# A change to a kernel

A Trainium2 kernel in raw Bass. Each change is traced through the code before it is run; then its result is given, and at the end why.

## The inputs

From the reference program:

~~~python
D_MODEL = 2048
BATCH = 1
SEQ = 256
DEPTH = 1
N_HEADS = 16
HEAD_DIM = 128
D_ATTN = N_HEADS * HEAD_DIM
MOBA_BLOCK = 256
MOBA_TOPK = 3
Q_CHUNK = 16
ROPE_THETA = 500000.0
ROT_DIM = HEAD_DIM // 4
D_RNN = 2048
N_RNN_BLOCKS = 16
RNN_BLOCK = D_RNN // N_RNN_BLOCKS
CONV_WIDTH = 4
LRU_C = 8.0
MEM_LEN = 256
MEM_HEADS = 4
MEM_HEAD_DIM = 128
D_MEM = MEM_HEADS * MEM_HEAD_DIM
D_FF = -(-8 * D_MODEL // (3 * 256)) * 256
IN_WIDTH = 2 * D_RNN + 3 * D_ATTN + 2 * D_MODEL
RMS_EPS = 1e-6
NEG_INF = -1e30
kernel_name = "hawk_moba_gated_hybrid"
_drawn_inputs = setup_inputs
def setup_inputs(seed: int = 0) -> dict:
    key = jax.random.key(seed)
    ks = jax.random.split(key, 32)
    f32 = jnp.float32
    def nrm(k, shape, fan_in):
        return jax.random.normal(k, shape, f32) * (fan_in ** -0.5)
    def gain(k, shape):
        return 1.0 + 0.02 * jax.random.normal(k, shape, f32)
    def bias(k, shape):
        return 0.01 * jax.random.normal(k, shape, f32)
    L = DEPTH
    x = jax.random.normal(ks[0], (BATCH, SEQ, D_MODEL), f32)
    mem = jax.random.normal(ks[1], (BATCH, MEM_LEN, D_MODEL), f32)
    offset = jax.random.randint(ks[2], (BATCH, 1), 0, 1024, dtype=jnp.int32)
    positions = (offset + jnp.arange(SEQ, dtype=jnp.int32)[None, :]).astype(jnp.int32)
    a_init = jax.random.uniform(ks[3], (L, D_RNN), f32, 0.9, 0.999)
    lru_lambda = jnp.log(a_init) - jnp.log1p(-a_init)
    return {
        "x": x,
        "mem": mem,
        "positions": positions,
        "norm_mix_g": gain(ks[4], (L, D_MODEL)),
        "w_in": nrm(ks[5], (L, D_MODEL, IN_WIDTH), D_MODEL),
        "conv_w": nrm(ks[6], (L, CONV_WIDTH, D_RNN), CONV_WIDTH),
        "conv_b": bias(ks[7], (L, D_RNN)),
        "lru_w_a": nrm(ks[8], (L, N_RNN_BLOCKS, RNN_BLOCK, RNN_BLOCK), RNN_BLOCK),
        "lru_b_a": bias(ks[9], (L, D_RNN)),
        "lru_w_i": nrm(ks[10], (L, N_RNN_BLOCKS, RNN_BLOCK, RNN_BLOCK), RNN_BLOCK),
        "lru_b_i": bias(ks[11], (L, D_RNN)),
        "lru_lambda": lru_lambda,
        "w_rnn_proj": nrm(ks[12], (L, D_RNN, D_MODEL), D_RNN),
        "w_attn_proj": nrm(ks[13], (L, D_ATTN, D_MODEL), D_ATTN),
        "w_mix_out": nrm(ks[14], (L, D_MODEL, D_MODEL), D_MODEL),
        "norm_xq_g": gain(ks[15], (L, D_MODEL)),
        "norm_mem_g": gain(ks[16], (L, D_MODEL)),
        "w_xq": nrm(ks[17], (L, D_MODEL, D_MEM), D_MODEL),
        "w_xkv": nrm(ks[18], (L, D_MODEL, 2 * D_MEM), D_MODEL),
        "w_xo": nrm(ks[19], (L, D_MEM, D_MODEL), D_MEM),
        "norm_ffn_g": gain(ks[20], (L, D_MODEL)),
        "w_ffn_gate": nrm(ks[21], (L, D_MODEL, D_FF), D_MODEL),
        "w_ffn_up": nrm(ks[22], (L, D_MODEL, D_FF), D_MODEL),
        "w_ffn_down": nrm(ks[23], (L, D_FF, D_MODEL), D_FF),
        "norm_final_g": gain(ks[24], (D_MODEL,)),
    }
def setup_inputs(seed=0):
    import zlib
    import numpy as np
    out = dict(_drawn_inputs(seed))
    spreads = {}
    factors = {'norm_mix_g': 7.397,
     'conv_b': 7.219,
     'lru_b_a': 8.0,
     'lru_b_i': 8.0,
     'norm_xq_g': 8.0,
     'norm_mem_g': 8.0,
     'norm_ffn_g': 16.387,
     'norm_final_g': 8.076}
    for name, (base, spread) in spreads.items():
        noise = np.random.default_rng([zlib.crc32(name.encode()), seed]).standard_normal(out[name].shape)
        drawn = base * np.exp(spread * noise) if base else spread * noise
        out[name] = __import__('jax').numpy.asarray(drawn.astype(out[name].dtype))
    for name, factor in factors.items():
        out[name] = (out[name] * factor).astype(out[name].dtype)
    return out
~~~

## The kernel

This version passes the check below. Parts that the changes do not touch are left out, as marked.

~~~python
import numpy as np
import concourse.bass as bass
from concourse import mybir
from contextlib import ExitStack
F32 = mybir.dt.float32
F32R = mybir.dt.float32r
I32 = mybir.dt.int32
ALU = mybir.AluOpType
ACT = mybir.ActivationFunctionType
AX = mybir.AxisListType.X
P = 128
SEQ, D, F, MEM = 256, 2048, 5632, 256
TT = SEQ // P
GW = 512
KG = D // GW
NB = GW // P
KT = D // P
R = 4
LEAD = R
CK = 2
CG = KT // CK
WARM_UP = 4
EPS = 1e-6
ATT_SCALE = float(P) ** -0.5
FA, FB = 6, 5
ROT = 16
IN_COLS = {"xr": 0, "yr": D, "q": 2 * D, "k": 3 * D, "v": 4 * D, "g_rnn": 5 * D, "g_attn": 6 * D}
GELU_C = 0.7978845608028654
TWO_PI = 6.283185307179586
MAGIC = 12582912.0
PI_PARTS = [6.25, 0.03125, 0.0019340515136718750]
PI_PARTS.append(TWO_PI - sum(PI_PARTS))
GROUPS = []
# ... lines 34 to 44 left out
UP_PLAN = "O0 O1 W3 O2 O4 W5 O6 O7".split()
RNN_PLANS = {0: "T0+1 O3 W2 O5 W4 O6 O7".split(), 2: "O0 O1 W2 O3 O5 W4 O6 O7".split()}
KEY_PLAN = "O0 O1 W3 O2 O4 W5 O6 O7".split()
FIRST_UP_PLAN = "O0 O1 O2 O4 W3 O5 O6 O7".split()
DOWN_PLAN = {("a", 0): "O0 O1 O3 W2 O5 O7 W4 O8 W6 O9 O10 O11".split(),
# ... lines 50 to 52 left out
R_SUMS = [int(_step[1:]) for _step in RNN_PLANS[0] if _step[0] == "W"]
K_SUMS = [int(_step[1:]) for _step in KEY_PLAN if _step[0] == "W"]
X_SUMS = [int(_step[1:]) for _step in UP_PLAN if _step[0] == "W"]
F_SUMS = {_part: sorted({int(_step[1:]) for (_of, _j), _plan in DOWN_PLAN.items() if _of == _part for _step in _plan if _step[0] == "W"})
          for _part in ("a", "b")}
N0, GI, END, KIND, STEPS = {}, {}, {}, {}, {}
def steps_of(plan):
    steps = []
    for step in plan:
        if step[0] == "T":
            kps = [int(kp) for kp in step[1:].split("+")]
            steps += [("O", kp, half) for half in range(2) for kp in kps]
            continue
        kp = int(step[1:])
        steps += [("O", kp, 0), ("O", kp, 1)] if step[0] == "O" else [("A", kp, 0), ("B", kp, 1), ("C", kp, None), ("D", kp, None)]
    return steps
PLACED = []
# ... lines 70 to 95 left out
CHUNKS = _n
OPENING = [(_name, _c) for _c in range(CG) for _name in ("g_rnn", "xr")]
END["g_rnn", 0] = len(OPENING) - 1
LOADED = [_n for _n in range(CHUNKS) if KIND.get(_n) not in ("C", "D")]
LOAD_OF = {_n: _load for _load, _n in enumerate(LOADED)}
SUMMED = {_kind: sorted(_n for _n in KIND if KIND[_n] == _kind) for _kind in "CD"}
SUM_OF = {_n: _w + 1 for _kind in "CD" for _w, _n in enumerate(SUMMED[_kind])}
FIRST_SUM = {_first: next((_kp for _kind, _kp, _ in _steps if _kind == "A"), None) for _first, _steps in STEPS.items()}
def last_sum(first):
    kinds = [kind for kind, _, _ in STEPS[first]]
    return len(kinds) - 1 - kinds[::-1].index("D") if "D" in kinds else None
LAST_HALVES = [slice(D - GW, D - GW // 2), slice(D - GW // 2, D)]
OUT_PARTS = [slice(0, GW), slice(GW, D - GW), slice(D - GW, D)]
CW, CB, BA, BI, LAM = 0, 4, 5, 6, 7
def build(nc, dram):
    ctx = ExitStack()
    with ctx:
        sems = {}
        def sem(name):
            if name not in sems:
                sems[name] = ctx.enter_context(nc.semaphore(name))
            return sems[name]
        K1 = 1024
        total = 207 * K1
        ctx.enter_context(nc.sbuf_tensor("arena", [P, total], mybir.dt.uint8))
        arena = nc.sbuf_base - total
        top = [0]
        def region(size):
            top[0] += size
            assert top[0] <= total
            return arena + top[0] - size
        def at(name, offset, shape, dt=F32):
            return nc.alloc_sbuf_tensor_at(name, [P] + shape, dt, offset=offset)
        def new(name, shape, dt=F32):
            size = 4 * int(np.prod(shape))
            return at(name, region((size + 31) // 32 * 32), shape, dt)
# ... lines 132 to 136 left out
        U, V, G, S = region(32 * K1), region(32 * K1), region(16 * K1), region(16 * K1)
# ... lines 138 to 166 left out
        fold = at("fold", S, [2, TT, GW])
# ... lines 168 to 171 left out
        STAGE = [region(4 * K1), region(4 * K1)]
        ks_hi = at("x_sums_hi", STAGE[0], [2, 4, P], F32R)
        xs_lo = at("x2_sums_lo", STAGE[1], [2, 4, P], F32R)
        stage = [at(f"stage{n}", STAGE[n], [TT, GW]) for n in range(2)]
        silu = stage[0]
        LW = region(8 * K1)
# ... lines 178 to 180 left out
        PAD = region(4 * NB * (4 + SEQ))
# ... lines 182 to 200 left out
        pw, ones, warm = new("minus_half", [TT]), new("ones", [1]), new("unused", [1])
        ss = {n: new("ss_" + n, [TT, KG]) for n in ("x1", "x2")}
        ss["x3"] = new("ss_x3", [TT, KG + 1])
        ss.update({n: new("ss_" + n, [TT]) for n in ("x", "mem")})
        var = {n: new("var_" + n, [TT]) for n in ss}
        rstd = {n: new("rstd_" + n, [TT]) for n in ss}
        hrstd = {n: new("hrstd_" + n, [TT]) for n in ss}
        base = new("var_base", [TT])
        mem_parts = new("mem_parts", [TT, 2])
        silu_scale = new("silu_scale", [TT])
        smax, nmax = new("smax", [TT, NB]), new("nmax", [TT, NB])
        psum_, rsum = new("prob_sum", [TT, NB]), new("prob_rsum", [TT, NB])
        gps = [ctx.enter_context(nc.psum_tensor(f"group{p}", [P, TT, GW], F32)) for p in range(2)]
        side = [ctx.enter_context(nc.psum_tensor(f"side{p}", [P, NB, SEQ], F32)) for p in range(2)]
        P7, P6, P1, Q5 = [side[i // 2][:, 2 * (i % 2):2 * (i % 2) + 2, :].rearrange("p a b -> p (a b)") for i in range(4)]
        raw_full = [sem(f"raw_full{s}") for s in range(R)]
        hi_ready = [sem(f"hi_ready{s}") for s in range(R)]
        w_ready = [sem(f"w_ready{s}") for s in range(R)]
        w_used = [sem(f"w_used{s}") for s in range(R)]
        taken = [sem(f"taken{p}") for p in range(2)]
        START = 1
        def slot_of(n):
            return n % R, n // R
        def fold_of(first):
            return kq_fold if first[0] == "k" else fold
        def raw_of(n):
            return LOAD_OF[n] % R, LOAD_OF[n] // R
        def buf_of(g):
            return g % 2, g // 2
        def wait_product(engine, end):
            s, used = slot_of(end - 1)
            engine.wait_ge(w_used[s], START + used + 1)
        def wait_taken(engine, g):
            p, before = buf_of(g)
            engine.wait_ge(taken[p], START + before + 1)
# ... lines 236 to 238 left out
            def load(n, w, row, col):
                s, _ = raw_of(n)
                if LOAD_OF[n] >= R:
                    earlier, used = slot_of(LOADED[LOAD_OF[n] - R])
                    sync.wait_ge(w_ready[earlier], START + used + 1)
                sync.dma_start(raw[:, s], w[row:row + CK * P, col:col + GW].rearrange("(k p) n -> p k n", p=P)).then_inc(raw_full[s], 16)
            def group(n, w, col, rows_=KT, row0=0):
                for c in range(rows_ // CK):
                    load(n + c, w, row0 + c * CK * P, col)
            def pair(first, ws, row0, cols):
                for c, (_, kp, half) in enumerate(STEPS[first]):
                    if half is not None:
                        load(N0[first] + c, ws[half], row0 + kp * CK * P, cols[half])
            def x_pair(c):
                sync.dma_start(xT_in[:, c * CK:(c + 1) * CK, :], dram["x_T"][:, c * CK:(c + 1) * CK, :]).then_inc(sem(f"xT_loaded{c}"), 16)
            w_in = dram["w_in"]
            def in_group(name, j):
                group(N0[name, j], w_in, IN_COLS[name] + j * GW)
# ... lines 257 to 304 left out
        def _(pool):
            G_ = nc.gpsimd
# ... lines 307 to 310 left out
            def then(inst):
                chain[0] += 1
                inst.then_inc(sem("pool_chain"), 1)
                pool.wait_ge(sem("pool_chain"), chain[0])
            def root_of(name):
                pool.wait_ge(sem("var_" + name), 1)
                G_.tensor_tensor(rstd[name][:, :], var[name][:, :], pw[:, :], ALU.pow).then_inc(sem("rstd_" + name), 1)
            def rstd_of_mean(name, value):
                pool.wait_ge(sem(name + "_mean"), value)
                then(G_.tensor_scalar(var[name][:, :], ss[name][:, :], EPS, None, ALU.add))
                then(G_.tensor_tensor(rstd[name][:, :], var[name][:, :], pw[:, :], ALU.pow))
                G_.tensor_scalar(hrstd[name][:, :], rstd[name][:, :], 0.5, None, ALU.mult).then_inc(sem("rstd_" + name), 1)
            def block_params(j):
                if j >= 2:
                    pool.wait_ge(sem("rnn_lo"), j - 1)
                G_.tensor_copy(pj[j % 2][:, 0:BA + 1, :], params[:, 0:BA + 1, j * NB:(j + 1) * NB])
                for row, src in ((BI, half_bi), (LAM, neg_sp4)):
                    last = G_.tensor_copy(pj[j % 2][:, row, :], src[:, j * NB:(j + 1) * NB])
                last.then_inc(sem("pj_ready"), 1)
# ... lines 330 to 351 left out
            then(G_.tensor_tensor(rstd["mem"][:, :], var["mem"][:, :], pw[:, :], ALU.pow))
            G_.tensor_scalar(hrstd["mem"][:, :], rstd["mem"][:, :], 0.5, None, ALU.mult).then_inc(sem("rstd_mem"), 1)
            for j in range(KG):
                cols = slice(j * GW, (j + 1) * GW)
# ... lines 356 to 364 left out
            for tt in range(TT):
                pool.wait_ge(sem("var_x3"), tt + 1)
                G_.tensor_tensor(rstd["x3"][:, tt:tt + 1], var["x3"][:, tt:tt + 1], pw[:, 0:1], ALU.pow).then_inc(sem("rstd_x3"), 1)
        @block.tensor
        def _(pe):
            for signal in w_used:
                pe.sem_inc(signal, START)
            def products(out, h, l, s, k, start, stop):
                nc.tensor.matmul(out, h, whi[:, s, k, :], start=start, stop=False)
                nc.tensor.matmul(out, h, wlo[:, s, k, :], start=False, stop=False)
                return nc.tensor.matmul(out, l, whi[:, s, k, :], start=False, stop=stop)
            def gemm_of(stage, j, xh, xl, tiles=KT, last=None):
                p, before = buf_of(GI[stage, j])
                for c in range(tiles // CK if last is None else last):
# ... lines 379 to 425 left out
            def transpose(src, dst, done):
                for k in range(NB):
                    for tt in range(TT):
                        last = nc.tensor.transpose(dst[:, k, tt * P:(tt + 1) * P], src[:, tt, k * P:(k + 1) * P], ident)
                last.then_inc(sem(done), 1)
            def yr_T(j):
                wait_taken(pe, GI["yr", j])
                pe.wait_ge(sem("r_z"), j + 1)
                transpose(rtok, side[0], "yr_T")
# ... lines 435 to 558 left out
            def merge_T(j):
                pe.wait_ge(sem("merged"), j + 1)
                transpose(stage[j % 2], side[j % 2], "merged_T")
            def res_T(name, g, j):
                wait_taken(pe, g)
                transpose(xres[:, :, j * GW:(j + 1) * GW], side[j % 2], name + "_T")
# ... lines 565 to 643 left out
            def inner_T(i):
                pe.wait_ge(sem("inner_tok"), i)
                transpose(stage[0], side[0], "inner_T")
            sums_made, inners = 3, 0
# ... lines 648 to 698 left out
        def _(act):
            def splits(n, count):
                for c in range(count):
                    yield c
                    m = n + c + LEAD
                    if m < CHUNKS:
                        s, used = slot_of(m)
                        if m in LOAD_OF:
                            r, turn = raw_of(m)
                            src = raw[:, r]
                            act.wait_ge(raw_full[r], 16 * (turn + 1))
                        else:
                            src = w_sums[:, "CD".index(KIND[m])]
                            act.wait_ge(sem("sum_" + KIND[m]), SUM_OF[m])
                        ks = slice(1, 2) if KIND.get(m) == "B" else slice(0, CK)
                        act.wait_ge(w_used[s], START + used)
                        nc.scalar.activation(whi[:, s, ks], src[:, ks], ACT.Copy).then_inc(hi_ready[s], 1)
            def evac(g, end, dst, scale, func):
                p, _ = buf_of(g)
                wait_product(act, end)
                for tt in range(TT):
                    last = nc.scalar.activation(dst[tt], gps[p][:, tt, :], func, scale=scale[:, tt:tt + 1])
                last.then_inc(taken[p], 1)
            def toks(x):
                return [x[:, tt, :] for tt in range(TT)]
            def copy(dst, src, ready, value, done):
                act.wait_ge(sem(ready), value)
                nc.scalar.activation(dst, src, ACT.Copy).then_inc(sem(done), 1)
            def gained_hi(src, gain, dst_hi, j, ready, value, done, signal_after=()):
                act.wait_ge(sem(ready), value)
                for b in range(NB):
                    kt = j * NB + b
                    last = nc.scalar.activation(dst_hi[:, kt, :], src[:, b, :], ACT.Copy, scale=gains[:, gain, kt:kt + 1])
                    if b == NB - 1 or b in signal_after:
                        last.then_inc(sem(done), 1)
            made = [0, 0]
            def sums_hi(dst, src):
                made[1] += 1
                act.wait_ge(sem("sums"), made[1])
                nc.scalar.activation(dst, src, ACT.Copy).then_inc(sem("sums_hi"), 1)
            def first_fold(first, c):
                if last_sum(first) is not None and c == last_sum(first) + 1:
                    wait_product(act, N0[first] + c)
                    nc.scalar.activation(fold_of(first)[:, 0, 0, :], P1, ACT.Copy).then_inc(sem("fold_copied"), 1)
            squared = [0]
            def squares(src, name, j):
                if squared[0]:
                    act.wait_ge(sem("squared"), squared[0])
                for tt in range(TT):
                    last = nc.scalar.activation(junk[:, tt, :], src[:, tt, j * GW:(j + 1) * GW], ACT.Square, accum_out=ss[name][:, tt, j:j + 1])
                last.then_inc(sem("squared"), 1)
                squared[0] += 1
            def first_hi(s):
                act.wait_ge(raw_full[s], 16)
                nc.scalar.activation(whi[:, s], raw[:, s], ACT.Copy).then_inc(hi_ready[s], 1)
            def x_hi(c):
                act.wait_ge(sem(f"xT_loaded{c}"), 16)
                for kt in range(c * CK, (c + 1) * CK):
                    last = nc.scalar.activation(xhi[:, kt, :], xT_in[:, kt, :], ACT.Copy, scale=gains[:, 0, kt:kt + 1])
                last.then_inc(sem("x_hi"), 1)
# ... lines 759 to 766 left out
            for k, (loaded, value, done) in enumerate(((sem("first_loaded"), 32, sem("first_hi")), (raw_full[0], 16, hi_ready[0]))):
                act.wait_ge(loaded, value)
                if k == 1:
                    act.wait_ge(sem("xT_loaded0"), 16)
                nc.scalar.activation(xhi[:, k, :], xT_in[:, k, :], ACT.Copy, scale=gains[:, 0, k:k + 1]).then_inc(sem("x_hi"), 1)
                nc.scalar.activation(whi[:, 0, k, :], raw[:, 0, k, :], ACT.Copy).then_inc(done, 1)
            for n in range(1, R):
# ... lines 774 to 776 left out
            def x_square(quarter):
                q = slice(quarter * NB, (quarter + 1) * NB)
                nc.scalar.activation(x_sq[:, q, :], xT_in[:, q, :], ACT.Square).then_inc(sem("x_squared"), 1)
            def evac_in(stage, j, dst, scale, func):
                evac(GI[stage, j], END[stage, j], dst, scale, func)
            def rnn_tail(c, j):
# ... lines 783 to 795 left out
                if c == 3:
                    act.wait_ge(sem("one_less_a2"), j + 1)
                    nc.scalar.activation(root[:, :, :], root[:, :, :], ACT.Sqrt, scale=-0.25).then_inc(sem("root"), 1)
                if c == 4:
                    act.wait_ge(sem("gelu_arg"), j + 1)
                    nc.scalar.activation(gelu[:, :, :], gelu[:, :, :], ACT.Tanh, scale=GELU_C * 0.044715).then_inc(sem("gelu_tanh"), 1)
                if c == 6:
                    act.wait_ge(sem("rnn_val"), j + 1)
                    nc.scalar.activation(vhi[:, j * NB:(j + 1) * NB, :], yT[:, :, :], ACT.Copy, scale=0.5).then_inc(sem("rnn_hi"), 1)
            for j in range(KG):
                for c in splits(N0["g_rnn", j], CG):
# ... lines 807 to 817 left out
                for c in splits(N0["xr", j], CG):
# ... lines 819 to 824 left out
                    if j == 0 and c == 5:
                        act.wait_ge(sem("x_sums"), 1)
                        nc.scalar.activation(ss["x"][:, :], side[1][:, 0, 0:TT], ACT.Copy, scale=1.0 / D).then_inc(sem("x_mean"), 1)
                    if c == (7 if j == 0 else 0):
                        if j == 0:
                            act.wait_ge(sem("rstd_x"), 1)
                        evac_in("g_rnn", j, [gated[:, tt, j * GW:(j + 1) * GW] for tt in range(TT)], hrstd["x"], ACT.Tanh)
                for c in splits(N0["yr", j], CG):
# ... lines 833 to 854 left out
                    if c == 7:
# ... lines 856 to 858 left out
                        act.wait_ge(sem("r_abs"), j + 1)
                        nc.scalar.activation(rgate[:, :, :], rgate[:, :, :], ACT.Tanh, scale=0.5).then_inc(sem("r_tanh"), 1)
            for c in splits(N0["k", 0], CG):
                rnn_tail(c, KG - 1)
            for q in range(0, KG, 2):
                first = ("rnn_out", q)
                for c in splits(N0[first], len(STEPS[first])):
# ... lines 866 to 868 left out
                    if q == 2 and c == 0:
                        act.wait_ge(sem("angles"), 1)
                        nc.scalar.activation(rope[:, 2], rope[:, 0], ACT.Sin)
                        nc.scalar.activation(rope[:, 3], rope[:, 0], ACT.Sin, scale=0.5).then_inc(sem("sines"), 1)
            def mem_squares(part):
                act.wait_ge(sem("mem_tok_loaded"), 16 * (part + 1))
                nc.scalar.activation(mem_tok[:, :], mem_tok[:, :], ACT.Square, accum_out=mem_parts[:, part // 2, part % 2:part % 2 + 1])\
                    .then_inc(sem("mem_squared"), 1)
            def scaled(x, what, j):
                wait_taken(act, GI[what, j])
                for tt in range(TT):
                    last = nc.scalar.activation(x[:, tt, :], x[:, tt, :], ACT.Copy, scale=rstd["x"][:, tt:tt + 1])
                last.then_inc(sem("kq_scaled"), 1)
# ... lines 882 to 928 left out
            def merge_hi(j):
                act.wait_ge(sem("merged_T"), j + 1)
                nc.scalar.activation(mhi[:, j * NB:(j + 1) * NB, :], side[j % 2][:, :, :], ACT.Copy, scale=0.5).then_inc(sem("merged_hi"), 1)
            for j in range(KG):
                for c in splits(N0["attn_out", j], CG):
# ... lines 934 to 976 left out
                    for half in range(2):
                        two = slice(2 * half, 2 * half + 2)
                        act.wait_ge(sem("cross_o"), half + 1)
                        nc.scalar.activation(chi[:, two, :], side[half][:, 0:NB:2, :], ACT.Copy).then_inc(sem("cross_hi"), 1)
            for j in range(KG):
                for c in splits(N0["cross_out", j], 2):
                    if c == 1 and j >= 1:
                        gained_hi(side[(j - 1) % 2], 3, xhi, j - 1, "x2_T", j, "x2_hi")
                        squares(xres, "x2", j - 1)
            def gate_tanh(first):
                wait_taken(act, GI[first])
                for tt in range(TT):
                    last = nc.scalar.activation(silu[:, tt, :], fold[:, 0, tt, :], ACT.Tanh, scale=hrstd["x2"][:, tt:tt + 1])
                last.then_inc(sem("tanh"), 1)
            def inner_split(kt0, summed):
                made[0] += 1
                act.wait_ge(sem("inner_T"), made[0])
                if summed:
                    nc.scalar.activation(f_in[:, :, :], side[0][:, 0:CK, :], ACT.Copy)
                nc.scalar.activation(inner_hi[:, kt0:kt0 + NB, :], side[0][:, :, :], ACT.Copy).then_inc(sem("inner_hi"), 1)
            for part, groups in (("a", FA), ("b", FB)):
                for j in range(groups):
                    first = ("gate_" + part, j)
                    summed = 2 * (j - 1) in F_SUMS[part]
                    for c in splits(N0[first], len(STEPS[first])):
                        first_fold(first, c)
                        if (part, j) == ("a", 0):
                            if c == 2:
                                gained_hi(side[1], 3, xhi, KG - 1, "x2_T", KG, "x2_hi")
                                squares(xres, "x2", KG - 1)
                            if c == 1:
                                sums_hi(xs_hi[:, :, :, :], x_sum[:, :, :, :])
                        if j > 0:
                            if c == 0:
                                gate_tanh(("gate_" + part, j - 1))
                            if c == 3:
                                inner_split((j - 1) * NB, summed)
                            if c == 5 and summed:
                                sums_hi(fs_hi[:, F_SUMS[part].index(2 * (j - 1))], f_sum[:, :, :])
                for q in range(0, KG if part == "a" else KG // 2, 2):
                    first = ("down_" + part, q)
                    for c in splits(N0[first], len(STEPS[first])):
                        first_fold(first, c)
                        if c == 0 and q == 0:
                            gate_tanh(("gate_" + part, groups - 1))
                        if c == 3 and q == 0:
                            inner_split((groups - 1) * NB, False)
            first = ("down_b", KG // 2)
            count = len(STEPS[first])
            for c in splits(N0[first], count):
                first_fold(first, c)
                if c == 1:
                    wait_taken(act, GI["down_b", 1])
                    squares(xres, "x3", 0)
# ... lines 1031 to 1037 left out
            for tt in range(TT):
# ... lines 1039 to 1043 left out
                cols = OUT_PARTS[1]
                nc.scalar.activation(xres[:, tt, cols], xres[:, tt, cols], ACT.Copy, scale=rstd["x3"][:, tt:tt + 1]).then_inc(sem("out_middle"), 1)
                act.wait_ge(sem("out_middle"), tt + 1)
                act.dma_start(dram["out"][tt * P:(tt + 1) * P, cols], xres[:, tt, cols]).then_inc(sem("out_stored"), 16)
        @block.vector
        def _(dve):
            V_ = nc.vector
            for signal in (*w_ready, *taken):
                dve.sem_inc(signal, START)
            def splits(n, count):
                for c in range(count):
                    yield c
                    m = n + c + LEAD
                    if m < CHUNKS:
                        s, used = slot_of(m)
                        if KIND.get(m) == "A":
                            weight_sums(m)
                        ks = slice(1, 2) if KIND.get(m) == "B" else slice(0, CK)
                        src = raw[:, raw_of(m)[0]] if m in LOAD_OF else w_sums[:, "CD".index(KIND[m])]
                        dve.wait_ge(hi_ready[s], used + 1)
                        V_.tensor_tensor(wlo[:, s, ks], src[:, ks], whi[:, s, ks].bitcast(F32), ALU.subtract).then_inc(w_ready[s], 1)
# ... lines 1065 to 1080 left out
            def then(inst):
                chain[0] += 1
                inst.then_inc(sem("vector_chain"), 1)
                dve.wait_ge(sem("vector_chain"), chain[0])
            def marked(inst):
                chain[0] += 1
                inst.then_inc(sem("vector_chain"), 1)
                return chain[0]
            marks = {}
            def gained_lo(src, gain, hi, lo, j, name):
                dve.wait_ge(sem(name + "_hi"), j + 1)
                for b in range(NB):
                    kt = j * NB + b
                    last = V_.scalar_tensor_tensor(lo[:, kt, :], src[:, b, :], gains[:, gain, kt:kt + 1], hi[:, kt, :].bitcast(F32), ALU.mult, ALU.subtract)
                last.then_inc(sem(name + "_lo"), 1)
            def variance(name):
                dve.wait_ge(sem("squared"), KG * ORDER[name])
                then(V_.tensor_reduce(var[name][:, :], ss[name][:, :, :], AX, ALU.add))
                V_.tensor_scalar(var[name][:, :], var[name][:, :], 1.0 / D, EPS, ALU.mult, ALU.add).then_inc(sem("var_" + name), 1)
            ORDER = {"x1": 1, "x2": 2, "x3": 3}
            def halve(name):
                dve.wait_ge(sem("rstd_" + name), 1)
                then(V_.tensor_scalar(hrstd[name][:, :], rstd[name][:, :], 0.5, None, ALU.mult))
                then(V_.tensor_tensor(silu_scale[:, :], hrstd[name][:, :], rstd[name][:, :], ALU.mult))
            def lo_prologue():
                dve.wait_ge(sem("params_loaded"), 16)
                then(V_.tensor_scalar(sp[:, 1, :], params[:, LAM, :], -1.0, None, ALU.mult))
                V_.tensor_scalar(sp[:, 2, :], sp[:, 1, :], 0.0, -4.0, ALU.max, ALU.mult)
                V_.tensor_tensor(sp[:, 0, :], params[:, LAM, :], sp[:, 1, :], ALU.min).then_inc(sem("neg_abs_lam"), 1)
                V_.tensor_scalar(half_bi[:, :], params[:, BI, :], 0.5, None, ALU.mult)
                def first_lo(s):
                    dve.wait_ge(hi_ready[s], 1)
                    V_.tensor_tensor(wlo[:, s], raw[:, s], whi[:, s].bitcast(F32), ALU.subtract).then_inc(w_ready[s], 1)
                for k, (hi, lo) in enumerate(((sem("first_hi"), sem("first_lo")), (hi_ready[0], w_ready[0]))):
                    dve.wait_ge(sem("x_hi"), k + 1)
                    V_.scalar_tensor_tensor(xlo[:, k, :], xT_in[:, k, :], gains[:, 0, k:k + 1], xhi[:, k, :].bitcast(F32), ALU.mult, ALU.subtract)\
                        .then_inc(sem("x_lo"), 1)
                    dve.wait_ge(hi, 1)
                    V_.tensor_tensor(wlo[:, 0, k, :], raw[:, 0, k, :], whi[:, 0, k, :].bitcast(F32), ALU.subtract).then_inc(lo, 1)
                for n in range(1, R):
                    if n == 2:
                        x_lo(1)
                    first_lo(n)
                dve.wait_ge(sem("exp_lam"), 1)
                e, w, w2 = sp[:, 1, :], sp[:, 0, :], sp[:, 3, :]
                then(V_.tensor_scalar(w, e, 2.0, None, ALU.add))
                then(V_.reciprocal(w2, w))
                then(V_.tensor_tensor(w, e, w2, ALU.mult))
                V_.tensor_tensor(w2, w, w, ALU.mult).then_inc(sem("series_arg"), 1)
            def x_lo(c):
                dve.wait_ge(sem("x_hi"), c + 2)
                for kt in range(c * CK, (c + 1) * CK):
                    last = V_.scalar_tensor_tensor(xlo[:, kt, :], xT_in[:, kt, :], gains[:, 0, kt:kt + 1], xhi[:, kt, :].bitcast(F32), ALU.mult, ALU.subtract)
                last.then_inc(sem("x_lo"), 1)
            def rnn_tail(c, j):
# ... lines 1136 to 1148 left out
                if c == 4:
                    dve.wait_ge(sem("vector_chain"), marks["ix"])
                    dve.wait_ge(sem("root"), j + 1)
                    then(V_.tensor_tensor(igate[:, :, :], igate[:, :, :], root[:, :, :], ALU.mult))
# ... lines 1153 to 1155 left out
                if c == 5:
                    dve.wait_ge(sem("gelu_tanh"), j + 1)
                    then(V_.scalar_tensor_tensor(yT[:, :, :], gelu[:, :, :], 1.0, yT[:, :, :], ALU.add, ALU.mult))
                    dve.wait_ge(sem("vector_chain"), marks["scanned"])
                    V_.tensor_tensor(yT[:, :, :], yT[:, :, :], conv[:, :, :], ALU.mult).then_inc(sem("rnn_val"), 1)
                if c == 7:
# ... lines 1162 to 1164 left out
            def add_squares(dst, src, squares_in):
                dve.wait_ge(sem("x_squared"), squares_in)
                then(V_.tensor_tensor(x_sq[:, dst, :], x_sq[:, dst, :], x_sq[:, src, :], ALU.add))
            made = [0, 0, 0, 0]
            def sums_of(dst, src):
                A11, A21, A12, A22 = src[..., 0, 0:P], src[..., 0, P:2 * P], src[..., 1, 0:P], src[..., 1, P:2 * P]
                then(V_.tensor_tensor(dst[..., 0, :], A21, A22, ALU.subtract))
                V_.tensor_tensor(dst[..., 2, :], A21, A11, ALU.subtract)
                then(V_.tensor_tensor(dst[..., 1, :], A11, dst[..., 0, :], ALU.subtract))
                V_.tensor_tensor(dst[..., 3, :], A12, dst[..., 1, :], ALU.subtract).then_inc(sem("sums"), 1)
            def sums_lo(dst, src, hi):
                made[2] += 1
                dve.wait_ge(sem("sums_hi"), made[2])
                V_.tensor_tensor(dst, src, hi.bitcast(F32), ALU.subtract).then_inc(sem("sums_lo"), 1)
            def fold_rest(first, c):
                at_, fold = last_sum(first), fold_of(first)
                if at_ is not None and c == at_ + 1:
                    made[3] += 1
                    dve.wait_ge(sem("fold_copied"), made[3])
                    wait_product(dve, N0[first] + c)
                    then(V_.tensor_tensor(fold[:, 1, 0, :], fold[:, 0, 0, :], P6, ALU.subtract))
                    then(V_.tensor_tensor(fold[:, 0, 1, :], fold[:, 1, 0, :], P7, ALU.subtract))
                if at_ is not None and c == at_ + 2:
                    V_.tensor_tensor(fold[:, 1, 1, :], Q5, fold[:, 0, 1, :], ALU.subtract)
                    then(V_.tensor_tensor(fold[:, 1, 0, :], Q5, fold[:, 1, 0, :], ALU.subtract))
                    dve.sem_inc(sem("folded"), 1)
            def join(first, half, end):
                p, _ = buf_of(GI[first] + half)
                fold = fold_of(first)
                wait_product(dve, end)
                if last_sum(first) is None:
                    V_.tensor_copy(fold[:, half], gps[p][:, :, :]).then_inc(taken[p], 1)
                else:
                    V_.tensor_tensor(fold[:, half], fold[:, half], gps[p][:, :, :], ALU.add).then_inc(taken[p], 1)
            V_.memset(xTp[:, :, :], 0.0).then_inc(sem("pad_zero"), 1)
            lo_prologue()
# ... lines 1201 to 1258 left out
            def gate_rnn(q, half):
                if q == 0 and half == 0:
                    for i in range(KG - 2, KG):
                        wait_taken(dve, GI["g_rnn", i])
                cols = slice((q + half) * GW, (q + half + 1) * GW)
                wait_taken(dve, GI["rnn_out", q + half])
                marks["gated"] = marked(V_.scalar_tensor_tensor(gated[:, :, cols], gated[:, :, cols], 1.0, fold[:, half], ALU.add, ALU.mult))
# ... lines 1266 to 1281 left out
            def rotate(x, what, j):
# ... lines 1283 to 1294 left out
                V_.tensor_tensor(x1, rt[:, 0], rt[:, 1], ALU.subtract)
                V_.tensor_tensor(x2, rt[:, 2], rt[:, 3], ALU.add).then_inc(sem(what + "_rot"), 1)
            for j in range(KG):
                if j == 0:
                    for c in splits(N0["q", j], CG):
# ... lines 1300 to 1303 left out
                        if c == 4:
                            dve.wait_ge(sem("vector_chain"), marks["gated"])
                            picked = [x[:, :, :].rearrange("p (j b) t -> p j b t", b=NB)[:, 1:3, 2:4, :].bitcast(F32) for x in (xhi, xlo)]
                            then(V_.tensor_tensor(both[:, :, :, :], picked[0], picked[1], ALU.add))
# ... lines 1308 to 1318 left out
                for c in splits(N0["v", j], CG):
# ... lines 1320 to 1323 left out
                    if c == 5:
# ... lines 1325 to 1327 left out
                        V_.tensor_tensor(prob[:, :, P:3 * P], side[1][:, :, :], mask.unsqueeze(1).to_broadcast([P, NB, 2 * P]), ALU.add)\
                            .then_inc(sem("vector_chain"), 1)
                        chain[0] += 1
                        marks["masked"] = chain[0]
                    if c == 7:
                        dve.wait_ge(sem("vector_chain"), marks["masked"])
                        V_.tensor_reduce(smax[:, 0, :], prob[:, :, 0:P], AX, ALU.max)
                        then(V_.tensor_reduce(smax[:, 1, :], prob[:, :, P:3 * P], AX, ALU.max))
# ... lines 1336 to 1347 left out
            def merge(j):
                p, before = buf_of(GI["attn_out", j])
                cols = slice(j * GW, (j + 1) * GW)
                wait_product(dve, END["attn_out", j])
                wait_taken(dve, GI["g_attn", KG - 1])
                V_.scalar_tensor_tensor(stage[j % 2][:, :, :], sig_attn[:, :, cols], 1.0, gps[p][:, :, :], ALU.add, ALU.mult).then_inc(taken[p], 1)
                dve.wait_ge(taken[p], START + before + 1)
                V_.tensor_tensor(stage[j % 2][:, :, :], stage[j % 2][:, :, :], gated[:, :, cols], ALU.add).then_inc(sem("merged"), 1)
            def merge_lo(j):
                kts = slice(j * NB, (j + 1) * NB)
                dve.wait_ge(sem("merged_hi"), j + 1)
                V_.scalar_tensor_tensor(mlo[:, kts, :], side[j % 2][:, :, :], 0.5, mhi[:, kts, :].bitcast(F32), ALU.mult, ALU.subtract)\
                    .then_inc(sem("merged_lo"), 1)
            def add_group(g, end, j):
                p, _ = buf_of(g)
                cols = slice(j * GW, (j + 1) * GW)
                wait_product(dve, end)
                V_.tensor_tensor(xres[:, :, cols], xres[:, :, cols], gps[p][:, :, :], ALU.add).then_inc(taken[p], 1)
# ... lines 1366 to 1390 left out
            for c in splits(N0["mem_v", 0], CG):
# ... lines 1392 to 1405 left out
                if c == 6:
                    wait_product(dve, END["mem_v", 0])
                    p, _ = buf_of(GI["mem_v", 0])
                    for half in (slice(0, GW // 2), slice(GW // 2, GW)):
                        V_.tensor_scalar(vtok[:, 1, half], gps[p][:, 1, half], rstd["mem"][:, 1:2], None, ALU.mult).then_inc(sem("cv1"), 1)
                    dve.wait_ge(sem("cv0"), 1)
                    dve.sem_inc(taken[p], 1)
                if c == 7:
                    for half in range(2):
                        two = slice(2 * half, 2 * half + 2)
                        dve.wait_ge(sem("cross_hi"), half + 1)
                        V_.tensor_tensor(clo[:, two, :], side[half][:, 0:NB:2, :], chi[:, two, :].bitcast(F32), ALU.subtract).then_inc(sem("cross_lo"), 1)
            for j in range(KG):
                for c in splits(N0["cross_out", j], 2):
                    if c == 1 and j >= 1:
                        gained_lo(side[(j - 1) % 2], 3, xhi, xlo, j - 1, "x2")
                    if c == 1:
                        add_group(GI["cross_out", j], END["cross_out", j], j)
            def gate_silu():
                made[0] += 1
                dve.wait_ge(sem("tanh"), made[0])
                marks["silu"] = marked(V_.scalar_tensor_tensor(silu[:, :, :], silu[:, :, :], 1.0, fold[:, 0], ALU.add, ALU.mult))
            def inner_tok():
                dve.wait_ge(sem("vector_chain"), marks["silu"])
                for tt in range(TT):
                    last = V_.scalar_tensor_tensor(stage[0][:, tt, :], fold[:, 1, tt, :], silu_scale[:, tt:tt + 1], silu[:, tt, :], ALU.mult, ALU.mult)
                last.then_inc(sem("inner_tok"), 1)
            def inner_rest(kt0):
                made[1] += 1
                dve.wait_ge(sem("inner_hi"), made[1])
                V_.tensor_tensor(inner_lo[:, kt0:kt0 + NB, :], side[0][:, :, :], inner_hi[:, kt0:kt0 + NB, :].bitcast(F32), ALU.subtract)\
                    .then_inc(sem("inner_lo"), 1)
            for part, groups in (("a", FA), ("b", FB)):
                for j in range(groups):
                    first = ("gate_" + part, j)
                    summed = 2 * (j - 1) in F_SUMS[part]
                    count = len(STEPS[first])
                    for c in splits(N0[first], count):
                        fold_rest(first, c)
                        if (part, j) == ("a", 0):
                            if c == 3:
                                gained_lo(side[1], 3, xhi, xlo, KG - 1, "x2")
                                variance("x2")
                                halve("x2")
                            if c == 0:
                                dve.wait_ge(sem("x2_lo"), KG - 1)
                                picked = [x[:, :, :].rearrange("p (j b) t -> p j b t", b=NB)[:, 1:3, 2:4, :].bitcast(F32) for x in (xhi, xlo)]
                                then(V_.tensor_tensor(both[:, :, :, :], picked[0], picked[1], ALU.add))
                                sums_of(x_sum, both)
                            if c == 2:
                                sums_lo(xs_lo[:, :, :, :], x_sum[:, :, :, :], xs_hi[:, :, :, :])
                        if j > 0:
                            if c == 0:
                                gate_silu()
                                inner_tok()
                            if c == 3:
                                inner_rest((j - 1) * NB)
                            if c == 4 and summed:
                                sums_of(f_sum, f_in)
                            if c == 6 and summed:
                                w = F_SUMS[part].index(2 * (j - 1))
                                sums_lo(fs_lo[:, w], f_sum[:, :, :], fs_hi[:, w])
                        if c == count - 2:
                            join(first, 0, END[first])
                        if c == count - 1:
                            join(first, 1, END["up_" + part, j])
                for q in range(0, KG if part == "a" else KG // 2, 2):
                    first = ("down_" + part, q)
                    count = len(STEPS[first])
                    for c in splits(N0[first], count):
                        fold_rest(first, c)
                        if c == 0 and q == 0:
                            gate_silu()
                            inner_tok()
                        if c == 3 and q == 0:
                            inner_rest((groups - 1) * NB)
                        if last_sum(first) is not None and c in (last_sum(first) + 3, last_sum(first) + 4):
                            tt = c - last_sum(first) - 3
                            cols = xres[:, tt, q * GW:(q + 2) * GW].rearrange("p (h n) -> p h n", h=2)
                            if c == count - 1:
                                wait_taken(dve, GI["down_" + part, q])
                            then(V_.tensor_tensor(cols, cols, fold[:, :, tt, :], ALU.add))
                        if c >= count - 2:
                            h = c - (count - 2)
                            add_group(GI["down_" + part, q + h], END["down_" + part, q + h], q + h)
            def gained(j):
                dve.wait_ge(sem("gain_final_loaded"), 16)
                dve.wait_ge(sem("squared"), 2 * KG + j + 1)
                cols = slice(j * GW, (j + 1) * GW)
                V_.tensor_tensor(xres[:, :, cols], xres[:, :, cols], gain_final[:, cols].unsqueeze(1).to_broadcast([P, TT, GW]), ALU.mult)\
                    .then_inc(sem("gained"), 1)
# ... lines 1497 to 1533 left out
NAMES = ["x", "mem", "positions", "norm_mix_g", "w_in", "conv_w", "conv_b", "lru_w_a", "lru_b_a", "lru_w_i", "lru_b_i",
         "lru_lambda", "w_rnn_proj", "w_attn_proj", "w_mix_out", "norm_xq_g", "norm_mem_g", "w_xq", "w_xkv", "w_xo",
         "norm_ffn_g", "w_ffn_gate", "w_ffn_up", "w_ffn_down", "norm_final_g"]
PARAMS = ["conv_b", "lru_b_a", "lru_b_i", "lru_lambda", "norm_mix_g", "norm_xq_g", "norm_mem_g", "norm_ffn_g"]
def constants():
    c = np.zeros((P, 3 * P + ROT), np.float32)
    c[:, 0:P] = np.eye(P)
    c[:, 2 * P:3 * P] = np.where(np.arange(P)[None, :] > np.arange(P)[:, None], -1e30, 0.0)
    c[:, 3 * P:] = np.power(np.float32(500000.0), -np.arange(ROT, dtype=np.float32) / np.float32(ROT))
    return c
def kernel(**inputs):
# ... lines 1545 to 1561 left out
    for name, a in arrays.items():
        tensors[name[3:]] = nc.dram_tensor(name, a.shape, mybir.dt.from_np(a.dtype), kind="ExternalInput").ap()
    tensors["out"] = nc.dram_tensor("out", (SEQ, D), F32, kind="ExternalOutput").ap()
# ... lines 1565 to 1568 left out
~~~

## The check

Each version is built for the chip and then run in the instruction-level simulator with its race detector on. The run must end, and the outputs must be finite and agree with the reference within bounds. A version can fail by a data race, a semaphore race, a deadlock, NaN or inf, wrong values, a read of memory that it has not written, or a refusal by the build. The simulator fills memory that was never written with NaN and refuses most reads of bytes that still belong to an earlier tile.

## Change 1, to the kernel above

~~~diff
--- before.py
+++ after.py
@@ -207,7 +207,6 @@
         hrstd = {n: new("hrstd_" + n, [TT]) for n in ss}
         base = new("var_base", [TT])
         mem_parts = new("mem_parts", [TT, 2])
-        silu_scale = new("silu_scale", [TT])
         smax, nmax = new("smax", [TT, NB]), new("nmax", [TT, NB])
         psum_, rsum = new("prob_sum", [TT, NB]), new("prob_rsum", [TT, NB])
         gps = [ctx.enter_context(nc.psum_tensor(f"group{p}", [P, TT, GW], F32)) for p in range(2)]
@@ -983,11 +982,12 @@
                     if c == 1 and j >= 1:
                         gained_hi(side[(j - 1) % 2], 3, xhi, j - 1, "x2_T", j, "x2_hi")
                         squares(xres, "x2", j - 1)
-            def gate_tanh(first):
+            def gate_silu(first):
                 wait_taken(act, GI[first])
+                act.wait_ge(sem("rstd_x2"), 1)
                 for tt in range(TT):
-                    last = nc.scalar.activation(silu[:, tt, :], fold[:, 0, tt, :], ACT.Tanh, scale=hrstd["x2"][:, tt:tt + 1])
-                last.then_inc(sem("tanh"), 1)
+                    last = nc.scalar.activation(silu[:, tt, :], fold[:, 0, tt, :], ACT.Silu, scale=rstd["x2"][:, tt:tt + 1])
+                last.then_inc(sem("silu"), 1)
             def inner_split(kt0, summed):
                 made[0] += 1
                 act.wait_ge(sem("inner_T"), made[0])
@@ -1008,7 +1008,7 @@
                                 sums_hi(xs_hi[:, :, :, :], x_sum[:, :, :, :])
                         if j > 0:
                             if c == 0:
-                                gate_tanh(("gate_" + part, j - 1))
+                                gate_silu(("gate_" + part, j - 1))
                             if c == 3:
                                 inner_split((j - 1) * NB, summed)
                             if c == 5 and summed:
@@ -1018,7 +1018,7 @@
                     for c in splits(N0[first], len(STEPS[first])):
                         first_fold(first, c)
                         if c == 0 and q == 0:
-                            gate_tanh(("gate_" + part, groups - 1))
+                            gate_silu(("gate_" + part, groups - 1))
                         if c == 3 and q == 0:
                             inner_split((groups - 1) * NB, False)
             first = ("down_b", KG // 2)
@@ -1098,10 +1098,6 @@
                 then(V_.tensor_reduce(var[name][:, :], ss[name][:, :, :], AX, ALU.add))
                 V_.tensor_scalar(var[name][:, :], var[name][:, :], 1.0 / D, EPS, ALU.mult, ALU.add).then_inc(sem("var_" + name), 1)
             ORDER = {"x1": 1, "x2": 2, "x3": 3}
-            def halve(name):
-                dve.wait_ge(sem("rstd_" + name), 1)
-                then(V_.tensor_scalar(hrstd[name][:, :], rstd[name][:, :], 0.5, None, ALU.mult))
-                then(V_.tensor_tensor(silu_scale[:, :], hrstd[name][:, :], rstd[name][:, :], ALU.mult))
             def lo_prologue():
                 dve.wait_ge(sem("params_loaded"), 16)
                 then(V_.tensor_scalar(sp[:, 1, :], params[:, LAM, :], -1.0, None, ALU.mult))
@@ -1421,14 +1417,13 @@
                         gained_lo(side[(j - 1) % 2], 3, xhi, xlo, j - 1, "x2")
                     if c == 1:
                         add_group(GI["cross_out", j], END["cross_out", j], j)
-            def gate_silu():
+            def inner_tok(second):
                 made[0] += 1
-                dve.wait_ge(sem("tanh"), made[0])
-                marks["silu"] = marked(V_.scalar_tensor_tensor(silu[:, :, :], silu[:, :, :], 1.0, fold[:, 0], ALU.add, ALU.mult))
-            def inner_tok():
-                dve.wait_ge(sem("vector_chain"), marks["silu"])
+                dve.wait_ge(sem("silu"), made[0])
+                wait_taken(dve, GI[second])
+                dve.wait_ge(sem("rstd_x2"), 1)
                 for tt in range(TT):
-                    last = V_.scalar_tensor_tensor(stage[0][:, tt, :], fold[:, 1, tt, :], silu_scale[:, tt:tt + 1], silu[:, tt, :], ALU.mult, ALU.mult)
+                    last = V_.scalar_tensor_tensor(stage[0][:, tt, :], fold[:, 1, tt, :], rstd["x2"][:, tt:tt + 1], silu[:, tt, :], ALU.mult, ALU.mult)
                 last.then_inc(sem("inner_tok"), 1)
             def inner_rest(kt0):
                 made[1] += 1
@@ -1446,7 +1441,6 @@
                             if c == 3:
                                 gained_lo(side[1], 3, xhi, xlo, KG - 1, "x2")
                                 variance("x2")
-                                halve("x2")
                             if c == 0:
                                 dve.wait_ge(sem("x2_lo"), KG - 1)
                                 picked = [x[:, :, :].rearrange("p (j b) t -> p j b t", b=NB)[:, 1:3, 2:4, :].bitcast(F32) for x in (xhi, xlo)]
@@ -1456,8 +1450,7 @@
                                 sums_lo(xs_lo[:, :, :, :], x_sum[:, :, :, :], xs_hi[:, :, :, :])
                         if j > 0:
                             if c == 0:
-                                gate_silu()
-                                inner_tok()
+                                inner_tok(("up_" + part, j - 1))
                             if c == 3:
                                 inner_rest((j - 1) * NB)
                             if c == 4 and summed:
@@ -1475,8 +1468,7 @@
                     for c in splits(N0[first], count):
                         fold_rest(first, c)
                         if c == 0 and q == 0:
-                            gate_silu()
-                            inner_tok()
+                            inner_tok(("up_" + part, groups - 1))
                         if c == 3 and q == 0:
                             inner_rest((groups - 1) * NB)
                         if last_sum(first) is not None and c in (last_sum(first) + 3, last_sum(first) + 4):
~~~

### Trace

1. The diff, hunk by hunk.
 - Allocation: `silu_scale` ([TT], 8 bytes, padded to 32) goes.
 - ACT function: `gate_tanh` becomes `gate_silu`. It adds `act.wait_ge(sem("rstd_x2"), 1)`, uses `ACT.Silu` with `scale=rstd["x2"]` in place of Tanh with `hrstd["x2"]`, and signals `silu` in place of `tanh`.
 - Two ACT call sites: renamed.
 - DVE `halve`: removed, with its wait on `rstd_x2`, its writes of `hrstd["x2"]` and `silu_scale`, and two chain steps.
 - DVE `gate_silu`: removed. `inner_tok(second)` waits on `silu`, on `taken` for `GI[second]` and on `rstd_x2`, and scales by `rstd["x2"]`.
 - The `halve("x2")` call: removed.
 - Two DVE call sites: `inner_tok(("up_" + part, j - 1))` and `inner_tok(("up_" + part, groups - 1))`.

2. Space. One 32-byte allocation disappears and the later `new` regions move down by 32, so alignment is kept. No region grows.

3. Arithmetic. Before: (tanh(g·r/2) + 1)·g, times u·(r/2)·r. Since (1 + tanh(z/2))/2 = sigmoid(z), that is g·r·sigmoid(g·r)·u·r. After: Silu(g·r)·u·r, with `fold[:, 0]` as g and `fold[:, 1]` as u. The two are equal, and both halves of `fold` hold unnormalised products, so each needs one factor r. `norm_ffn_g` is multiplied by 16.387, so g·r has a spread near 16; over 256 × 5632 values the extreme is around five spreads, about 82, and exp(82) is about 4e35, below fp32's limit. Is the operand form legal? The Trainium skill's ScalarE page gives func(scale·in + bias) with a per-partition [128,1] scale and lists Silu among the functions. `rstd["x2"][:, tt:tt + 1]` has the same shape as the old `hrstd` slice.

4. Table loading. Silu may need a different set from Tanh, Square or Copy. The compile places a load before each activation that needs one, so a set change costs time, not values. The skill does not say how the simulator evaluates Silu; that is a remaining uncertainty.

5. Who writes `rstd["x2"]` before its new readers? `root_of(name)` on Pool waits on `var_x2` and increments `rstd_x2` with its write. The call itself is in lines left out, but the removed `halve` already waited on that name and read that tensor, so a producer is implied. Both new readers, ACT and DVE, wait for value 1. Could the wait cycle? At ("a", 0), ACT does c = 2's `squares(xres, "x2", KG - 1)`, bringing `squared` to 8. DVE at c = 3 waits 4·2 = 8 in `variance("x2")` and signals `var_x2`. Pool then raises `rstd_x2`. ACT first asks for it at ("a", 1), c = 0, after its own c = 2 of group 0. No cycle.

6. Does any printed reader of `hrstd["x2"]` or `silu_scale` remain? The only ones were `gate_tanh` and the old `inner_tok`. `hrstd["x"]` and `hrstd["mem"]` are written on Pool and are unaffected. `halve` itself wrote `silu_scale`, so it was meaningful only for x2.

7. RAW on `fold[:, 0]` by ACT. `join(first, 0, ...)` writes all of `fold[:, 0]` and increments `taken[p]`; ACT runs `wait_taken(act, GI[first])`. If GI[first] is 2m, p is 0 and the threshold is START + m + 1, reached by that join. That wait stays, and orders the read.

8. RAW on `fold[:, 1]` by DVE. The old code had a DVE op and a chain wait between `join(first, 1, ...)` and `inner_tok`. Does removing them expose a same-engine read after write, which the VectorE page warns a DRAIN does not protect? `join` half 1 uses `buf_of(GI[first] + 1)` and increments that bank's `taken` with the write. `wait_taken(dve, GI[second])` waits for START + before + 1 on the up group. The builder lines for GI are left out; the pairs ("rnn_out", q + half) and ("down_a", q + h) show second members carrying their own GI key. With GI[second] = GI[first] + 1, this is exactly that join's increment, so the hazard is fenced. The next increment on that bank comes from a later group, so it cannot meet the wait early.

9. In-place `stage[0]`, first trip: ACT writes `silu` (= `stage[0]`) for group 0 during ("a", 1), c = 0, and raises `silu` to 1. DVE has made[0] = 1 and waits for 1. It reads `silu[:, tt]` and writes the same `stage[0][:, tt]` in one instruction with identical patterns. PE's `inner_T(i)` waits on `inner_tok`, and ACT's `inner_split` at c = 3 waits on `inner_T`. Middle trip ("a", 3): ACT's third Silu write follows its c = 3 wait for the second `inner_T`, so PE's reads and DVE's write are finished. Last of part a: `down_a`, q = 0, c = 0 makes the sixth, after the fifth `inner_split`. Part b's first Silu is the seventh, in ("gate_b", 1), after `down_a`'s `inner_split`. Part b's last is the eleventh, in `down_b` q = 0. ACT calls and DVE calls pair one to one: 5 + 1 + 4 + 1 = 11.

10. WAR on `fold[:, 0]`. DVE no longer reads it here; ACT does. DVE's next writes are in `fold_rest` at last_sum + 1, and in `join` at count - 2. With UP_PLAN the second D is step 15, so these begin at c = 16. DVE waited on `silu` at c = 0 of that group, after both ACT reads (the increment is on the last `tt`, and ScalarE is a strict FIFO). For ACT's own `first_fold` write of `fold[:, 0, 0, :]` at c = 16, the only earlier reader is now ACT itself; `inner_split` at c = 3 stands between, whose wait on `inner_T` follows `silu`. That also covers DVE's reads. Without sums the join alone writes, after the same `silu` wait.

11. Waits that went with removed blocks: `rstd_x2` on DVE is restored inside `inner_tok`; `tanh` is replaced by `silu`; `marks["silu"]` covered the DVE product that no longer exists. `chain[0]` counts with each remaining `then` or `marked`, so thresholds shrink with the increments. Could that chain wait have covered something else? Between it and the sums, `sums_of(f_sum, f_in)` is preceded by `inner_rest`'s `inner_hi` wait, which covers `f_in`; `both` and `x_sum` have their own `then` and `sums`.

12. Deadlock at c = 0: DVE waits on ACT's `silu`; ACT waits on `taken` from DVE's earlier count - 2 join, and on `rstd_x2`. Neither depends on DVE's later work. The weight splits ACT owes follow in the same order as before.

13. PSUM: the new code reads only SBUF, so bank use is unchanged. The semaphore `silu` has one producer (ACT) and one waiter (DVE), and only grows.

14. Weighing. No printed line leaves a hazard. The riskiest new access is DVE's read of `fold[:, 1]`, closed by `wait_taken(dve, GI[second])`; next is ACT's read of `rstd["x2"]`, closed by its own wait. The residual doubts are Silu's support and the unseen GI keys. The forecast is that the version passes.

Verdict before the run: it passes the check (chance of passing: 77 in 100).

### Result

The version passed the check.

## Why change 1 passed

A near version failed with a data race:

~~~text
RaceCondition: Single-core race (core 0)
READ(fold_86) without proper synchronization with prior op WRITE(fold_86) which is DVE instruction #815, but this READ is only synchronized with DVE instructions through #813.
Prior Instruction I-14660 : DVE TensorTensor wait:S[w_used1]>=99 out=[dt.float32@fold_86_set+1024:[[2048, 128], [1, 1024]]] in=[dt.float32@fold_86_set+1024:[[2048, 128], [1, 1024]], dt.float32@group0_set:[[1024, 128], [1, 1024]]] op=AluOpType.add  update:S[taken0]++1
[cut]
~~~

From that version to this one:

~~~diff
--- before.py
+++ after.py
@@ -1418,7 +1418,8 @@
                     if c == 1:
                         add_group(GI["cross_out", j], END["cross_out", j], j)
-            def inner_tok():
+            def inner_tok(second):
                 made[0] += 1
                 dve.wait_ge(sem("silu"), made[0])
+                wait_taken(dve, GI[second])
                 dve.wait_ge(sem("rstd_x2"), 1)
                 for tt in range(TT):
@@ -1450,5 +1451,5 @@
                         if j > 0:
                             if c == 0:
-                                inner_tok()
+                                inner_tok(("up_" + part, j - 1))
                             if c == 3:
                                 inner_rest((j - 1) * NB)
@@ -1468,5 +1469,5 @@
                         fold_rest(first, c)
                         if c == 0 and q == 0:
-                            inner_tok()
+                            inner_tok(("up_" + part, groups - 1))
                         if c == 3 and q == 0:
                             inner_rest((groups - 1) * NB)
~~~

The easiest place to break is DVE's read of `fold[:, 1]` in `inner_tok`. That half was last written by `join(first, 1, ...)`, whose `tensor_tensor` add carries `.then_inc(taken[p], 1)`. Before the change, `dve.wait_ge(sem("vector_chain"), marks["silu"])` stood in between; the silu product that this mark named came after the join on DVE. With that product moved to ACT, the `silu` wait orders only what ACT waited for: `wait_taken(act, GI[first])`, the gate half. `wait_taken(dve, GI[second])` now fences the up half.

The near version lacks exactly that line and its argument. Its message names a DVE add into `fold_86_set+1024`, 1024 elements, which is `fold[:, 1]` of shape [2, 2, 512], reading `group0` and updating `taken0`. The reader is synchronised with DVE only through #813, while the write is #815. The reading instruction is not printed; likely it is the `scalar_tensor_tensor` in `inner_tok`.

The Trainium skill's VectorE page says that program order on DVE does not by itself make a read after write safe, and the message refuses this read as not synchronised with the write; for the race detector a wait or an explicit drain is needed here. ACT's `rstd["x2"]` read is closed by `act.wait_ge(sem("rstd_x2"), 1)`.

The trace in hindsight. Step 8 decided it: it found the removed fence on `fold[:, 1]` and closed it with `wait_taken(dve, GI[second])`.

Step 7's "If GI[first] is 2m, p is 0" is only a supposition; the near version's message has the half-1 add read `group0` and update `taken0`, so at that join the gate half used bank 1. The argument holds for either parity.

Step 8's GI[second] = GI[first] + 1 rested on left-out lines, as it said; the pass is consistent with it. Step 10's "With UP_PLAN the second D is step 15" recounts correctly: 6 O steps give 12 entries, 2 W steps give 8, and the second D is index 15. Step 6 left out one reader: `halve` itself read `hrstd["x2"]` to make `silu_scale`; it was removed too, so the conclusion stands.

The pass settles the doubt about Silu for the simulator; on a chip, not run.

To carry over. When an elementwise step moves from VectorE to ScalarE, list what the old VectorE completion wait also covered, and check that each operand VectorE itself wrote earlier still has a semaphore wait before VectorE reads it.
